# A change to a kernel

A Trainium2 kernel in raw Bass. Each change is traced through the code before it is run; then its result is given, and at the end why.

## The inputs

From the reference program:

~~~python
D_MODEL = 1024
BATCH = 1
SEQ = 256
DEPTH = 1
GRID_W = 64
CTX_LEN = 256
RET_HEADS = 8
RET_QK_DIM = 64
RET_V_DIM = 128
RET_QK_WIDTH = RET_HEADS * RET_QK_DIM
RET_V_WIDTH = RET_HEADS * RET_V_DIM
CHUNK = 128
ROPE_BASE = 10000.0
FOURIER_GROUPS = 4
FOURIER_GROUP_DIM = 128
FOURIER_WIDTH = FOURIER_GROUPS * FOURIER_GROUP_DIM
Q_OFF = 0
K_OFF = Q_OFF + RET_QK_WIDTH
V_OFF = K_OFF + RET_QK_WIDTH
G_OFF = V_OFF + RET_V_WIDTH
F_OFF = G_OFF + RET_V_WIDTH
IN_COLS = F_OFF + FOURIER_WIDTH
N_BRANCHES = 2
FFN_DIM = 2816
CONV_W = 3
N_MOD = 6
EPS = 1e-6
CHUNK_2 = 64
RMS_EPS = 1e-6
RW_HEADS = 8
RW_HEAD_DIM = 64
RW_WIDTH = RW_HEADS * RW_HEAD_DIM
RW_DECAY_LORA = 64
RW_AAA_LORA = 64
RW_GATE_LORA = 128
RW_GN_EPS = 64e-5
ML_HEADS = 4
ML_HEAD_DIM = 128
ML_WIDTH = ML_HEADS * ML_HEAD_DIM
ML_CONV = 4
ML_NORM_EPS = 1e-5
N_BRANCH = 2
PEER_HEADS = 8
PEER_KEYS = 128
PEER_EXPERTS = PEER_KEYS * PEER_KEYS
PEER_QDIM = 256
PEER_HALF = PEER_QDIM // 2
PEER_TOPK = 16
def setup_inputs(seed=0):
    out = dict(first_inputs(seed))
    for name, value in second_inputs(seed + 1).items():
        if name != "x":
            out[name + "_2"] = value
    return out
def setup_inputs(seed=0):
    import zlib
    import numpy as np
    out = dict(_drawn_inputs(seed))
    spreads = {}
    factors = {'b_mod': 2.731,
     'b_branch_gate': 36.556,
     'conv_b': 6.423,
     'norm1_g_2': 2.767,
     'rw_a0_2': 3.164,
     'rw_k_k_2': 64.0,
     'rw_k_a_2': 4.749,
     'rw_gn_w_2': 41.584,
     'rw_gn_b_2': 41.92,
     'ml_conv_q_b_2': 59.304,
     'ml_conv_k_b_2': 63.312,
     'ml_b_i_2': 64.0,
     'ml_norm_w_2': 39.84,
     'gate_b_2': 7.488,
     'norm2_g_2': 25.536,
     'final_g_2': 7.718}
    for name, (base, spread) in spreads.items():
        noise = np.random.default_rng([zlib.crc32(name.encode()), seed]).standard_normal(out[name].shape)
        drawn = base * np.exp(spread * noise) if base else spread * noise
        out[name] = __import__('jax').numpy.asarray(drawn.astype(out[name].dtype))
    for name, factor in factors.items():
        out[name] = (out[name] * factor).astype(out[name].dtype)
    return out
~~~

## The kernel

This version passes the check below. Parts that the changes do not touch are left out, as marked.

~~~python
from contextlib import ExitStack
import numpy as np
import concourse.bass as bass
from concourse import mybir
P = 128
D = 1024
KD = D // P
L = 256
RING = 3
LOOP = 6
F32 = mybir.dt.float32
F32R = mybir.dt.float32r
U32 = mybir.dt.uint32
ALU = mybir.AluOpType
ACT = mybir.ActivationFunctionType
AX = mybir.AxisListType.X
EXP_HALF = float(np.exp(-0.5))
PAGES = [("mod", 8), ("q", 2), ("k", 2), ("v", 4), ("g", 4), ("f", 2), ("bg", 8), ("ro", 4), ("fo", 2),
         ("wo", 4), ("up", 22), ("dn", 11), ("lora", 1), ("rkv", 6), ("mqk", 4), ("mv", 2), ("mo", 2),
         ("gt", 8), ("pm", 2), ("pr", 2), ("w2", 4), ("wq", 8), ("peer", 128)]
PAGE = {}
NPAGES = 0
for _name, _n in PAGES:
    PAGE[_name] = NPAGES
    NPAGES += _n
MOD2 = 16
SPLIT0 = PAGE["q"]
TURNS = [("q", 2), ("k", 4), ("v", 8), ("g", 4), ("f", 2), ("bg", 8), ("ro", 4), ("fo", 4), ("wo", 4), ("up", 22),
         ("dn", 4), ("lora", 1), ("rkv", 6), ("mqk", 4), ("mv", 2), ("mo", 2), ("if", 1), ("gt", 8), ("pm", 4),
         ("pr", 4), ("w2", 4), ("wq", 8), ("peer", 128)]
# ... lines 31 to 49 left out
    at, out = 0, {}
# ... lines 51 to 56 left out
PCONST = [("ident", 128), ("ones", 128), ("bones", 128), ("iota", 128)]
CP, NP_ = widths(PCONST)
SEMS = """acc_free0 acc_free1 x_in mod_used lo_ready fin_out out_dma c_silu stat1 mod2_step mod2_mm w_if_ready const1_in
 decay_exp decay_m ffn_ready gelu_done gated gated_hi x_new mqk_pad bon_in w_exp rk_ready const2_in gram_sb
 p1_mm mt_ready places place_no placed hi_ready g_mm selt_sb piece_used acc_ready hn_mm hn_sq hn_sqmm
# ... lines 62 to 64 left out
 p1_sb x_mm xa_mm lv_sb u0_mm xa_sb s_sb sa_mm sa_sb ds_mm u0_sb y_mm y_sb xs_root x_in_psum subk_in key_sb
 key_mm selt_ready selt_mm oh_ready row_hot g_sb a_ready experts_done ach hn_cs hn_ln hn_root xfin c_in cols_in
 lg_ready root1 hraw h_hi wctx_arg wctx w_q part_hi decay_arg conv_mid conv_u mqk_conv lf_abs lf_ln mqk_taps
 m_arg m_exp zs_ready kk_root scan_done g_arg g_exp row_square fg_in fin_sq fin_root dch h_new part_in up_chain
 a_chain ret_ready mg_ready y_ready mod2_in0 mod2_in1""".split()
def build(nc, t, out):
    with ExitStack() as ctx:
        S = {n: ctx.enter_context(nc.semaphore(n)) for n in dict.fromkeys(SEMS)}
# ... lines 73 to 75 left out
        def place(name, off, shape, dt=F32):
            return nc.alloc_sbuf_tensor_at(name, [P, *shape], dt, offset=B0 + 4 * off)
# ... lines 78 to 90 left out
        def at(off, n, base=arena, **kw):
            v = base[:, off:off + n]
            return v.rearrange(kw.pop("r"), **kw) if kw else v
# ... lines 94 to 98 left out
        iota = pc[:, 384:512]
# ... lines 100 to 105 left out
        def w3(off, a, b=L):
            return arena[:, off:off + a * b].rearrange("p (a b) -> p a b", a=a)
# ... lines 108 to 148 left out
        mod_w = [at(off, 2048) for off in (8704, 10752)]
        mod_sum = [at(off, 2048) for off in (0, 27136)]
# ... lines 151 to 180 left out
        rw_tmp = w3(11776, 4)
        mg2 = w3(2048, 8)
        Xn = at(0, 2048, hx).rearrange("p (n s) -> p n s", n=16)
        XT = at(2048, 2048, hx).rearrange("p (n s) -> p n s", n=16)
        P1 = [at(off, 512).rearrange("p (n s) -> p n s", n=4) for off in (10240, 24352)]
        U0 = at(10752, 1024).rearrange("p (i n) -> p i n", i=2)
        ltmp = w3(23072, 4)
        xat = at(0, 1024, hx).rearrange("p (j i n) -> p j i n", j=4, i=2)
        lv = at(1024, 1024, hx).rearrange("p (i n) -> p i n", i=2)
        m_rows = at(21024, 2048).rearrange("p (r n) -> p r n", r=8)
        m_bc = w3(23072, 4, 512)
        m_e = w3(25120, 2, 512)
        m_p = w3(26144, 2, 512)
        m_dn = w3(27168, 4)
        qP = w3(4096, 16)
        s_sb = at(8192, 4096).rearrange("p (t g n) -> p t g n", t=2, g=16)
# ... lines 197 to 208 stand in the diff
        subk = at(28672, 2048).rearrange("p (g n) -> p g n", g=16)
        G = arena[:, 0:32768].rearrange("p (n e) -> p n e", e=128)
        selT = at(0, 768, late).rearrange("p (c n) -> p c n", c=3)
        row_hot = [v.rearrange("p (n e) -> p n e", n=4) for v in (at(768, 512, late), at(1280, 512, late), row_more, small)]
        gate_banks = (6, 7, 0, 1)
        col_hot = [v.rearrange("p (n e) -> p n e", n=2) for v in (at(1792, 256, late), cols[:, 0:256],
                                                                  pc[:, 0:256])]
        col_hot = [[v[:, 0], v[:, 1]] for v in col_hot] + [[cols[:, 256:384], pc[:, 256:384]]]
        gelu_t = at(0, 512, late).rearrange("p (b n) -> p b n", b=2)
        a_r = late_r[:, 768:1792].rearrange("p (c b n) -> p c b n", c=2, b=2)
        fin = at(0, 2048)
        mod = small[:, 0:96].rearrange("p (m c) -> p m c", c=2)
        csil = small[:, 96:112].rearrange("p (k c) -> p k c", c=2)
        gain = small[:, 112:128].rearrange("p (k c) -> p k c", c=2)
        lgpair = small[:, 128:136]
        lgrow = small[:, 136:152]
# ... lines 225 to 238 left out
        def _(sp):
# ... lines 240 to 246 left out
            for p in range(RING, SPLIT0 + RING):
                sp.wait_ge(S["mod_used"], p - RING + 1)
                page(p)
            rounds = (NPAGES - SPLIT0) // RING - 1
            with sp.Fori(0, rounds) as i:
                for u in range(RING):
                    sp.wait_ge(S["lo_ready"], 2 * RING * i + (2 * u + 2))
                    page(SPLIT0 + RING + u, i)
            for p in range(SPLIT0 + RING + RING * rounds, NPAGES):
                sp.wait_ge(S["lo_ready"], 2 * (p - SPLIT0 - RING) + 2)
# ... lines 257 to 262 left out
        def _(pool):
# ... lines 264 to 278 left out
            def gated_page(u, i=0):
# ... lines 280 to 287 left out
                g.tensor_tensor(lo, v, hi.bitcast(F32), ALU.subtract).then_inc(S["ffn_ready"], 1)
# ... lines 289 to 292 left out
                gated_page(u)
            pool.wait_ge(S["x_new"], 2)
            g.memset(mqk_raw[:, :, 0:3], 0.0).then_inc(S["mqk_pad"], 1)
            flat = "p j (i n) -> p (j i) n"
            pool.wait_ge(S["bon_in"], 1)
            pool.wait_ge(S["w_exp"], 3)
            g.tensor_tensor(kappa, zs[:, 4:8, :], winv, ALU.mult).then_inc(S["rk_ready"], 1)
            g.tensor_tensor(ar2[:, :, 1, :], wcum.rearrange(flat, i=2), zs[:, 0:4, :].rearrange(flat, i=2),
                            ALU.mult).then_inc(S["rk_ready"], 1)
            pool.wait_ge(S["const2_in"], 16)
            pool.wait_ge(S["gram_sb"], 16)
            for lev in range(5):
                m = c2("levels")[:, lev * P:(lev + 1) * P].unsqueeze(1).to_broadcast([P, 4, P])
                for gr in range(4):
                    if lev:
                        pool.wait_ge(S["p1_mm"], 4 * (lev - 1) + gr + 1)
                    g.tensor_tensor(mt[:, 4 * gr:4 * gr + 4, :], gram[:, 4 * gr:4 * gr + 4, 0, :], m,
# ... lines 310 to 330 stand in the diff
                                    piece[:, 0, c % 3].bitcast(F32), ALU.subtract).then_inc(S["lo_ready"], 1)
                if u >= 2:
                    number(u - 2)
            number(6)
            number(7)
        @block.tensor
        def _(pe):
            def piece_of(p):
                return 2 * (p - SPLIT0)
            def three(o, a, b, start, stop, skip=False):
                m = mm(o, a[1], b[0], start=start, stop=False, skip_group_check=skip)
                mm(o, a[0], b[0], start=False, stop=False, skip_group_check=skip)
                mm(o, a[0], b[1], start=False, stop=stop, skip_group_check=skip)
                return m, mm_last[0]
            mm_last = [None]
            def mm(*args, **kw):
                mm_last[0] = nc.tensor.matmul(*args, **kw)
# ... lines 348 to 350 left out
            def piece_in(c, i=0):
                pe.wait_ge(S["lo_ready"], c + 1 + 2 * LOOP * i)
# ... lines 353 to 356 left out
            def wide(p, T, rhs, ctx):
# ... lines 358 to 360 left out
                for s in range(2):
# ... lines 362 to 364 left out
                    for b, lhs in enumerate((h, hctx_r)[:1 + ctx]):
                        for e in range(2):
                            half = slice(e * P, (e + 1) * P)
                            for kk in range(4):
# ... lines 369 to 373 left out
                                first, last = three(ps[:, (T + b) % 2, e * L:(e + 1) * L], a, m_, k == 0 and e == 0, k == 7,
# ... lines 375 to 377 left out
                        if s == 1:
                            last.then_inc(S["acc_ready"], 1)
            def tile_in(k, sem, base, per=1):
                if k % per == 0:
                    pe.wait_ge(S[sem], base + k // per + 1)
            def fm_piece(c, o, rhs, i=0, ready=None):
                piece_in(c, i)
                for k in range(8):
                    if ready:
                        tile_in(k, *ready)
                    first, last = three(o, part(c, k), (rhs[0][:, k, :], rhs[1][:, k, :]), k == 0, k == 7)
                    if k == 0:
                        first.then_inc(S["piece_used"], 1)
                return last
            def fm_page(p, T, rhs, i=0, ready=None):
                turn(T, i)
                for s in range(2):
                    last = fm_piece(piece_of(p) + s, ps[:, T % 2, s * L:(s + 1) * L], rhs, i,
                                    ready if s == 0 else None)
                last.then_inc(S["acc_ready"], 1)
            def fm_pages(name, n, rhs, ready=None):
                rounds = n // LOOP if n >= 2 * LOOP else 0
                if rounds:
                    with pe.Fori(0, rounds) as i:
                        for u in range(LOOP):
                            fm_page(PAGE[name] + u, TURN[name] + u, rhs, i, ready if u == 0 else None)
                for u in range(LOOP * rounds, n):
                    fm_page(PAGE[name] + u, TURN[name] + u, rhs, 0, ready if u == 0 else None)
            def packed(name, T, K, rhs, ready, tiles=8, units=None):
                for n in units or range(tiles * K):
                    c, tile, k = piece_of(PAGE[name]) + n // 8, n // K, n % K
# ... lines 409 to 414 left out
                    first, last = three(ps[:, (T + tile // 2) % 2, (tile % 2) * L:(tile % 2 + 1) * L], part(c, n % 8),
# ... lines 416 to 418 left out
                    if tile % 2 == 1 and k == K - 1:
                        last.then_inc(S["acc_ready"], 1)
            def head_norm(src, sqb, pairs, weights, base, banks, between=None):
# ... lines 422 to 424 left out
                if between:
                    between()
                for q in range(pairs):
                    pe.wait_ge(S["hn_sq"], base + q + 1)
# ... lines 429 to 468 left out
            for u in range(2):
                wide(PAGE["k"] + u, TURN["k"] + 2 * u, h, True)
            for u in range(4):
                wide(PAGE["v"] + u, TURN["v"] + 2 * u, None, True)
# ... lines 473 to 480 left out
            fm_page(PAGE["bg"], TURN["bg"], h)
# ... lines 482 to 489 left out
            for u in range(1, 6):
# ... lines 491 to 493 left out
                fm_page(PAGE["bg"] + u, TURN["bg"] + u, h)
# ... lines 495 to 544 left out
            fm_page(PAGE["bg"] + 6, TURN["bg"] + 6, h)
# ... lines 546 to 550 left out
            fm_page(PAGE["bg"] + 7, TURN["bg"] + 7, h)
# ... lines 552 to 556 left out
            packed("dn", TURN["dn"], 22, ffn_r, ("ffn_ready", 2))
# ... lines 558 to 562 left out
            for u in range(2):
                wide(PAGE["mv"] + u, TURN["mv"] + u, None, False)
# ... lines 565 to 572 left out
            def gate_page(u):
                fm_page(PAGE["gt"] + u, TURN["gt"] + u, h)
# ... lines 575 to 710 left out
            for n in range(4):
                i, r0 = n // 2, (n % 2) * 64
                pe.wait_ge(S["s_sb"], n + 1)
# ... lines 714 to 753 left out
            def key_scores(n):
                T = TURN["wq"] + n
# ... lines 756 to 762 left out
            for n in range(8):
                fm_page(PAGE["wq"] + n, TURN["wq"] + n, h, 0, ("h_new", 16) if n == 0 else None)
# ... lines 765 to 768 left out
            for tt in range(2):
                pe.wait_ge(S["selt_ready"], tt + 1)
                pe.wait_ge(S["placed"], 8)
                for c in range(3):
                    m = nc.tensor.transpose(ps[:, 6 + tt, c * P:(c + 1) * P], selv[:, tt, c, :], ident)
# ... lines 774 to 792 left out
            C0, T0 = piece_of(PAGE["peer"]), TURN["peer"]
# ... lines 794 to 823 left out
        def _(act):
            A = nc.scalar.activation
            steps = [0]
            def ac(ins):
                steps[0] += 1
                ins.then_inc(S["ach"], 1)
                act.wait_ge(S["ach"], steps[0])
            def split(p, i=0):
                for s in range(2):
                    c = 2 * (p - SPLIT0) + s
                    if s == 0:
                        act.wait_ge(loaded[p % RING], 16 * (p // RING + 1 + LOOP // RING * i))
                    if c >= 2 or not isinstance(i, int):
                        act.wait_ge(S["piece_used"], c - 1 + 2 * LOOP * i)
                    A(piece[:, 0, c % 3], ring[:, p % RING, s], ACT.Copy).then_inc(S["hi_ready"], 1)
            def stage(name, n, epilogue=None):
                rounds = n // LOOP if n >= 2 * LOOP else 0
                if rounds:
                    for u in range(LOOP):
                        split(PAGE[name] + u + 1)
                        epilogue(u, 0)
                    with act.Fori(1, rounds) as i:
                        for u in range(LOOP):
                            split(PAGE[name] + u + 1, i)
                            epilogue(u, i)
                for u in range(LOOP * rounds, n):
                    if PAGE[name] + u + 1 < NPAGES:
                        split(PAGE[name] + u + 1)
# ... lines 852 to 856 left out
            def head_norm(src, sqb, pairs, base, banks, n, eps, between=None):
                for q in range(pairs):
                    act.wait_ge(S["hn_cs"], base + q + 1)
                    A(sqb[:, 2 * q:2 * q + 2, :], src[:, 2 * q:2 * q + 2, :], ACT.Square).then_inc(S["hn_sq"], 1)
                if between:
                    between()
                nc.scalar.preload_act_table_set("natural_log_exp_and_others")
                for q in range(pairs):
                    act.wait_ge(S["hn_sqmm"], base + q + 1)
                    A(sqb[:, 2 * q:2 * q + 2, :], ps[:, banks[q], :].rearrange("p (a n) -> p a n", a=2), ACT.Ln,
                      scale=1.0 / n, bias=eps).then_inc(S["hn_ln"], 1)
                for q in range(pairs):
                    act.wait_ge(S["hn_ln"], base + q + 1)
# ... lines 870 to 897 left out
            split(SPLIT0)
# ... lines 899 to 930 left out
            def hi_part(pairs, src, dst, sem, base=0):
                for q in range(pairs):
                    act.wait_ge(S[sem], base + q + 1)
                    A(dst[:, 2 * q:2 * q + 2, :], src[:, 2 * q:2 * q + 2, :], ACT.Copy).then_inc(S["part_hi"], 1)
            bg_sigmoids = sigmoids("bg", gates, "b_bg")
            def bg_page(u):
                split(PAGE["bg"] + u + 1)
                bg_sigmoids(u)
            split(PAGE["bg"] + 1)
# ... lines 940 to 963 left out
            split(PAGE["ro"])
# ... lines 965 to 998 left out
            stage("dn", 11, lambda u, i: x_squares((3, 6, 9).index(u), "dn") if u in (3, 6, 9) else None)
            x_squares(3, "dn")
# ... lines 1001 to 1020 left out
            def gate_page(u):
                split(PAGE["gt"] + u + 1)
# ... lines 1023 to 1098 left out
            head_norm(yT, rw_tmp, 2, 6, (4, 5), 64, eps_gn, lambda: split(PAGE["pm"] + 1))
            split(PAGE["pr"])
# ... lines 1101 to 1110 left out
            def key_evac(n):
                act.wait_ge(S["key_mm"], n + 1)
                A(s_sb[:, :, 2 * n:2 * n + 2, :].rearrange("p t g n -> p t (g n)"),
                  ps[:, 6 + n % 2, :].rearrange("p (t n) -> p t n", t=2), ACT.Copy).then_inc(S["key_sb"], 1)
            def wq_page(u, i):
                evac(TURN["wq"] + u, qP[:, 2 * u:2 * u + 2, :])
                if u >= 1:
                    key_evac(u - 1)
            stage("wq", 8, wq_page)
            key_evac(7)
            for tt in range(2):
                act.wait_ge(S["g_arg"], tt + 1)
                A(selv[:, tt, 2, :], selv[:, tt, 2, :], ACT.Exp).then_inc(S["g_exp"], 1)
# ... lines 1124 to 1132 left out
            def rows(i):
                for b in range(4):
                    r, done = row_hot[b], 2 * i + (b // 2 + 1)
                    if b % 2 == 1:
                        if not isinstance(i, int):
                            act.wait_ge(S["g_mm"], 8 * i + (2 * b - 6))
                        for e in range(4):
                            a = A(r[:, e, :], iota, ACT.Square, scale=-1.0,
# ... lines 1141 to 1144 left out
                    if b % 2 == 1:
                        act.wait_ge(S["row_square"], done)
# ... lines 1147 to 1161 left out
            E0 = PAGE["peer"]
            split(E0 + 1)
            gelu(0)
            gelu(1)
            with act.Fori(0, 126 // LOOP) as i:
                for u in range(LOOP):
                    split(E0 + 2 + u, i)
# ... lines 1169 to 1179 left out
        def _(dve):
            V = nc.vector
            TT, STT, TS = V.tensor_tensor, V.scalar_tensor_tensor, V.tensor_scalar
            steps = [0]
            def dv(ins):
                steps[0] += 1
                ins.then_inc(S["dch"], 1)
                dve.wait_ge(S["dch"], steps[0])
            def split(p, i=0):
                for s in range(2):
                    c = 2 * (p - SPLIT0) + s
                    dve.wait_ge(S["hi_ready"], c + 1 + 2 * LOOP * i)
                    TT(piece[:, 1, c % 3], ring[:, p % RING, s], piece[:, 0, c % 3].bitcast(F32),
                       ALU.subtract).then_inc(S["lo_ready"], 1)
            def stage(name, n, epilogue=None):
                rounds = n // LOOP if n >= 2 * LOOP else 0
                if rounds:
                    with dve.Fori(0, rounds) as i:
                        for u in range(LOOP):
                            split(PAGE[name] + u + 1, i)
                            if epilogue:
                                epilogue(u, i)
                for u in range(LOOP * rounds, n):
                    if PAGE[name] + u + 1 < NPAGES:
                        split(PAGE[name] + u + 1)
# ... lines 1205 to 1207 left out
            def lo_part(pairs, src, dst, sem=None):
                for q in range(pairs):
# ... lines 1210 to 1212 left out
                    ins = TT(dst[1][:, sl, :], src[:, sl, :], dst[0][:, sl, :].bitcast(F32), ALU.subtract)
# ... lines 1214 to 1217 left out
            def head_norm(src, sqb, pairs, base, banks, n, between=None, done=None):
                for q in range(pairs):
                    v = src[:, 2 * q:2 * q + 2, :]
                    dve.wait_ge(S["hn_mm"], base + q + 1)
                    STT(v, ps[:, banks[q], :].rearrange("p (a n) -> p a n", a=2), -1.0 / n, v, ALU.mult,
                        ALU.add).then_inc(S["hn_cs"], 1)
                if between:
                    between()
                for q in range(pairs):
                    v, w = src[:, 2 * q:2 * q + 2, :], sqb[:, 2 * q:2 * q + 2, :]
                    dve.wait_ge(S["hn_root"], base + q + 1)
                    ins = TT(v, v, w, ALU.mult)
                    if done:
                        ins.then_inc(S[done], 1)
                if not done:
                    dv(ins)
            his = [16]
            def x_norm(n, dst, gain, shift=None):
                dve.wait_ge(S["xs_root"], n + 1)
                sem = "xfin" if dst is xres else "hraw"
                for k in range(8):
                    STT(dst[:, k, :], xres[:, k, :], gain[:, k:k + 1], rs, ALU.mult, ALU.mult).then_inc(S[sem], 1)
                if dst is xres:
                    return
                for k in range(8):
                    his[0] += 1
                    dve.wait_ge(S["h_hi"], his[0])
                    STT(h[1][:, k, :], dst[:, k, :], 0.0 if shift is None else mod[:, shift + k, 0:1],
                        h[0][:, k, :].bitcast(F32), ALU.add, ALU.subtract).then_inc(S["h_new"], 1)
            dve.wait_ge(S["lg_ready"], 1)
            dv(TS(small[:, 128:152], small[:, 128:152], -1.0, None, ALU.mult))
            for g in range(4):
                dve.wait_ge(S["mod_used"], 2 * g + 2)
                V.tensor_copy(mrow[0:2, 512 * g:512 * g + 512], ps[0:2, 4 + g, :]).then_inc(S["mrow_sb"], 1)
            split(SPLIT0)
            dve.wait_ge(S["mod_cols"], 1)
            dv(TT(mod[:, 0:16, :], ps[:, 2, 0:32].rearrange("p (m c) -> p m c", c=2),
                  col("b_mod", 0, 16).unsqueeze(2).to_broadcast([P, 16, 2]), ALU.add))
            dv(TS(gain, mod[:, 8:16, :], 1.0, None, ALU.add))
            dv(TT(gain, gain, col("norm1_w", 0, 8).unsqueeze(2).to_broadcast([P, 8, 2]), ALU.mult))
            dve.wait_ge(S["root1"], 1)
            for c in range(2):
                hi, lo = (h, hctx_r)[c]
                for k in range(8):
                    STT((h_tmp, xctx)[c][:, k, :], (xres, xctx)[c][:, k, :], gain[:, k, c:c + 1],
                        rs1[:, c * L:(c + 1) * L], ALU.mult, ALU.mult).then_inc(S["hraw"], 1)
                for k in range(8):
                    dve.wait_ge(S["h_hi"], 8 * c + k + 1)
                    STT(lo[:, k, :], (h_tmp, xctx)[c][:, k, :], mod[:, k, c:c + 1], hi[:, k, :].bitcast(F32), ALU.add,
                        ALU.subtract).then_inc(S["h_ready"], 1)
            stage("q", 2)
            dve.wait_ge(S["const1_in"], 16)
            TT(wctx, c1("pos_ctx", "p (t n) -> p t n", t=2), lgrow.unsqueeze(1).to_broadcast([P, 2, 16]),
               ALU.mult).then_inc(S["wctx_arg"], 1)
            mod2 = [0]
            def mod2_steps(count):
                for _ in range(count):
# ... lines 1275 to 1277 left out
                    if k == 0:
                        ins = TS(acc, w, csil[:, k, 0:1], None, ALU.mult)
                    else:
                        dve.wait_ge(S["mod2_step"], n)
                        ins = STT(acc, w, csil[:, k, 0:1], acc, ALU.mult, ALU.add)
# ... lines 1283 to 1288 left out
            def late_mod(half):
                dve.wait_ge(S["mod2_mm"], half + 1)
                b, c, m = ((2, 32, 16), (7, 0, 32))[half]
                return TT(mod[:, m:m + 16, 0], ps[:, b, c:c + 16], col("b_mod", m, 16), ALU.add)
            late_mod(0)
            stage("f", 2)
            for q in range(4):
                if q == 3:
                    split(PAGE["bg"] + 1)
                cos = c1("cosq" if q < 2 else "cosk").unsqueeze(1).to_broadcast([P, 2, L])
                sin = c1("sinq" if q < 2 else "sink").unsqueeze(1).to_broadcast([P, 2, L])
# ... lines 1300 to 1302 left out
                TT(qk[:, 2 * q:2 * q + 2, :], qk[:, 2 * q:2 * q + 2, :], qraw[:, 2 * q:2 * q + 2, :],
                   ALU.add).then_inc(S["qk_ready"], 1)
            dve.wait_ge(S["wctx"], 1)
            for d, kw in enumerate((kw_f, kw_b)):
                for tt in range(2):
                    w = wctx[:, tt, 8 * d:8 * d + 8].unsqueeze(2).to_broadcast([P, 8, 64])
# ... lines 1309 to 1316 left out
            def decay_arg(n):
                d = decay[:, n % 2, :]
                dv(TS(d, c1("dist_f"), lgrow[:, n:n + 1], None, ALU.mult))
                STT(d, c1("dist_b"), lgrow[:, 8 + n:9 + n], d, ALU.mult, ALU.add).then_inc(S["decay_arg"], 1)
            def bg_page(u):
                split(PAGE["bg"] + u + 1)
            for u in range(1, 6):
                bg_page(u)
                if u == 3:
                    dv(late_mod(1))
                    dv(TS(gain2, mod[:, 32:40, 0], 1.0, None, ALU.add))
# ... lines 1328 to 1339 left out
            for q in range(2):
                dve.wait_ge(S["fourier2"], q + 1)
                V.tensor_copy(zT[:, 2 * q:2 * q + 2, :], ps[:, 6 + q, :].rearrange("p (a n) -> p a n", a=2)).then_inc(S["z_sb"], 1)
# ... lines 1343 to 1350 left out
            split(PAGE["ro"])
            lo_part(4, oT, o_r, "ret_ready")
            def merge_pages(names, pages, first_gate, gate, dst):
                def page_of(b, name):
                    def page(u_, i):
                        turns = 4 // pages[b]
                        for u in range(turns * u_, turns * (u_ + 1)):
# ... lines 1358 to 1364 left out
                            else:
                                TT(g2, v, g2, ALU.mult).then_inc(acc_free[T % 2], 1)
                                dve.wait_ge(acc_free[T % 2], T // 2 + 1)
                                TT(d2, d2, g2, ALU.add).then_inc(S["part_in"], 1)
                    return page
                return [page_of(b, name) for b, name in enumerate(names)]
            def merge(names, pages, gate, dst, dst_r):
                for name, n, page in zip(names, pages, merge_pages(names, pages, (0, 8), gate, dst)):
                    stage(name, n, page)
                lo_part(4, dst, dst_r, "mg_ready")
            def residual(name, gate=None):
                def add(u, i=0):
                    T = TURN[name] + u
                    dve.wait_ge(S["acc_ready"], T + 1)
                    if gate is None:
                        x2 = xres[:, 2 * u:2 * u + 2, :]
                        ins = TT(x2, x2, ps[:, T % 2, :].rearrange("p (a n) -> p a n", a=2), ALU.add)
                    else:
                        for s in range(2):
                            k = 2 * u + s
                            ins = STT(xres[:, k, :], ps[:, T % 2, s * L:(s + 1) * L], mod[:, gate + k, 0:1], xres[:, k, :],
                                      ALU.mult, ALU.add)
                    ins.then_inc(acc_free[T % 2], 1)
                if name == "dn":
                    stage(name, 11, lambda u, i: add((2, 5, 8, 10).index(u)) if u in (2, 5, 8, 10) else None)
                else:
                    stage(name, 4, add)
# ... lines 1392 to 1394 left out
                V.engine_nop().then_inc(S["x_new"], 1)
# ... lines 1396 to 1398 left out
            def conv_page(u, i):
# ... lines 1400 to 1403 left out
                for s in range(2):
                    x, y = ps[:, T % 2, s * L:(s + 1) * L], uav[:, 2 * b + s, :]
                    STT(y[:, 1:], x[:, :L - 1], cols[:, bass.ds(8 * LOOP * i + (c0 + 4 * s), 1)], y[:, 1:], ALU.mult,
                        ALU.add).then_inc(S["up_chain"], 1)
                    dve.wait_ge(S["up_chain"], 2 * n + (s + 1))
                    ins = STT(y[:, :L - 1], x[:, 1:], cols[:, bass.ds(8 * LOOP * i + (c0 + 4 * s + 2), 1)], y[:, :L - 1],
                              ALU.mult, ALU.add)
                    ins.then_inc(S["conv_u"] if s == 0 else acc_free[T % 2], 1)
            stage("up", 22, conv_page)
            residual("dn", 40)
            x_norm(1, xres, col("final_norm_w", 0, 8))
            dve.wait_ge(S["xfin"], 8)
            V.engine_nop().then_inc(S["x_new"], 1)
# ... lines 1417 to 1420 left out
            TT(w_if[1][:], c2("w_if", "p (k c) -> p k c", k=8), w_if[0][:].bitcast(F32), ALU.subtract).then_inc(S["w_if_ready"], 1)
            stage("rkv", 6)
            def token_shift(u, i):
# ... lines 1424 to 1427 left out
                V.tensor_scalar(zd[:, sl, 0], zraw[:, sl, 0], -1.0, None, ALU.mult)
                dv(TT(zd[:, sl, 1:], zraw[:, sl, :L - 1], zraw[:, sl, 1:], ALU.subtract))
                for n in range(*tiles):
                    ins = STT(zs[:, n, :], zd[:, n, :], col("mu", n), zraw[:, n, :], ALU.mult, ALU.add)
# ... lines 1432 to 1436 left out
            def gate_page(u):
                split(PAGE["gt"] + u + 1)
# ... lines 1439 to 1441 left out
            STT(r[:, 2, :], r[:, 1, :], -1.0, r[:, 1, :], ALU.mult, ALU.max).then_inc(S["lf_abs"], 1)
            dv(TS(r[:, 1, :], r[:, 1, :], 0.0, None, ALU.min))
            dv(V.memset(r[:, 7, :], 1.0))
            dve.wait_ge(S["lf_ln"], 1)
            dv(TT(r[:, 3, :], r[:, 1, :], r[:, 2, :], ALU.subtract))
            dv(V.tensor_tensor_scan(r[:, 1, :], r[:, 7, :], r[:, 3, :], 0.0, ALU.mult, ALU.add))
            dv(TT(r[:, 4, :], r[:, 0, :], r[:, 1, :], ALU.subtract))
            dv(V.tensor_tensor_scan(r[:, 5, :], r[:, 4, :], r[:, 4, :], 0.0, ALU.max, ALU.max))
            dv(TT(r[:, 6, :], r[:, 1, :], r[:, 5, :], ALU.add))
            TS(r[:, 6, :], r[:, 6, :], -1.0, 88.0, ALU.mult, ALU.min).then_inc(S["rows_done"], 1)
            gate_page(1)
            cq = COL["cqk"][0]
            for n in range(8):
                dve.wait_ge(S["mqk_conv"], n + 1)
                for tap in range(3):
                    ins = STT(mqk[:, n, :], mqk_raw[:, n, tap:tap + L], cols[:, cq + 5 * n + tap:cq + 5 * n + tap + 1],
                              mqk[:, n, :], ALU.mult, ALU.add)
# ... lines 1459 to 1462 left out
            def m_arg(n):
                dve.wait_ge(S["em_row"], n + 1)
                for st in range(2):
                    ins = TS(m_e[:, n % 2, st * L:(st + 1) * L], m_bc[:, n, 0:L], ucol[:, 4 * st + n:4 * st + n + 1], 0.0,
                             ALU.subtract, ALU.max)
                ins.then_inc(S["m_arg"], 1)
            def m_head(n):
# ... lines 1470 to 1472 left out
                dv(STT(d, den, -1.0, m_bc[:, n, L:2 * L], ALU.mult, ALU.max))
                dv(STT(d, den, 1.0, d, ALU.mult, ALU.max))
                dv(V.reciprocal(d, d))
# ... lines 1476 to 1478 left out
            for n in range(4):
# ... lines 1480 to 1486 left out
                STT(m_p[:, n % 2, :], ps[:, 2 + n % 2, :], 128.0 ** -0.5, m_e[:, n % 2, :], ALU.mult,
# ... lines 1488 to 1496 left out
            for n in range(4):
                ins = STT(so[:, n, :], m_dn[:, n, :], col("ml_norm", n), so[:, n, :], ALU.mult, ALU.mult)
            ins.then_inc(S["ym_ready"], 1)
            dve.wait_ge(S["zs_ready"], 3)
            for m in range(4):
                ins = TS(kk[:, m, :], zs[:, 4 + m, :], col("k_k", m), None, ALU.mult)
# ... lines 1503 to 1506 left out
            dv(TS(lw, lw, -EXP_HALF, None, ALU.mult))
            for m in range(4):
                ins = V.tensor_tensor_scan(cum[:, m, :], c2("scan"), lw[:, m, :], 0.0, ALU.mult, ALU.add)
            dv(ins)
            TT(wprev, cum, lw, ALU.subtract).then_inc(S["scan_done"], 1)
            gate_page(5)
            dve.wait_ge(S["lora_act"], 8)
            for m in range(4):
                ins = TS(bT[:, m, :], aT[:, m, :], -1.0, col("k_a", m), ALU.add, ALU.mult)
            dv(ins)
            dv(STT(zs[:, 4:8, :], bT, 1.0, zs[:, 4:8, :], ALU.add, ALU.mult))
            dv(TT(bon, zs[:, 0:4, :], zs[:, 4:8, :], ALU.mult))
            for m in range(4):
                ins = TS(bon[:, m, :], bon[:, m, :], col("r_k", m), None, ALU.mult)
            ins.then_inc(S["bon_in"], 1)
            for q in range(2):
                dve.wait_ge(S["kk_mm"], q + 1)
                TS(ltmp[:, 2 * q:2 * q + 2, :], ps[:, 2 + q, :].rearrange("p (a n) -> p a n", a=2), 1e-24, None,
# ... lines 1525 to 1535 left out
            STT(ar2[:, :, 0, :], wprev.rearrange(flat, i=2), -1.0, kk.rearrange(flat, i=2), ALU.mult, ALU.mult)
            TT(beta, bT, winv, ALU.mult).then_inc(S["alpha_ready"], 1)
            V.tensor_copy(wend, wcum[:, :, 63::64])
            gate_page(7)
            for n in range(16):
# ... lines 1541 to 1543 left out
                if n % 4 == 3:
                    X4, T4 = Xn[:, n - 3:n + 1, :], XT[:, n - 3:n + 1, :]
                    idb = ident.unsqueeze(1).to_broadcast([P, 4, P])
                    dve.wait_ge(S["l_mm"], g4 + 1)
                    l4 = ps[:, 6:8, 0:256].rearrange("p e (a n) -> p a e n", a=2)
                    dv(TT(X4.rearrange("p (a e) n -> p a e n", a=2), l4,
                          c2("m1").unsqueeze(1).unsqueeze(1).to_broadcast([P, 2, 2, P]), ALU.mult))
                    dve.wait_ge(S["gram_sb"], n + 1)
                    dv(TT(T4, gram[:, n - 3:n + 1, 0, :], c2("m1t").unsqueeze(1).to_broadcast([P, 4, P]), ALU.mult))
                    TT(X4, X4, idb, ALU.add)
                    TT(T4, T4, idb, ALU.add).then_inc(S["x_init"], 1)
            V.memset(states[:, 0], 0.0).then_inc(S["s_sb"], 1)
            for q in range(20):
                g4 = 4 * (q % 4)
                dve.wait_ge(S["x_mm"], q + 1)
                if q < 16:
                    TT(Xn[:, g4:g4 + 4, :], Xn[:, g4:g4 + 4, :], ps[:, 4 + q % 2, :].rearrange("p (a n) -> p a n", a=4), ALU.add)
                TT(XT[:, g4:g4 + 4, :], XT[:, g4:g4 + 4, :], ps[:, 6 + q % 2, :].rearrange("p (a n) -> p a n", a=4),
                   ALU.add).then_inc(S["x_sb"], 1)
            lo_part(2, so, ym_r, "y_ready")
            dve.wait_ge(S["u0_sb"], 2)
            for n in range(4):
# ... lines 1566 to 1569 left out
                TT(sa[rr, i, :].rearrange(by_row, e=2, v=64),
                   ps[rr, 2:4, 256 * c:256 * c + 256].rearrange("p e (j v) -> p e j v", v=64),
                   U0[rr, i, :].rearrange(by_row, e=2, v=64), ALU.add).then_inc(S["sa_sb"], 1)
                if n < 3:
                    dve.wait_ge(S["ds_mm"], n + 1)
                    dv(TT(states[:, n + 1], states[:, n], ps[:, 4 + c, 0:256].rearrange("p (j v) -> p j v", j=4), ALU.add))
                    TT(states[:, n + 1], states[:, n + 1], wend[:, :, n:n + 1].to_broadcast([P, 4, 64]),
                       ALU.mult).then_inc(S["s_sb"], 1)
                    dve.wait_ge(S["s_sb"], n + 2)
            for i in range(2):
                dve.wait_ge(S["y_mm"], i + 1)
                V.tensor_copy(yT[:, :, i * P:(i + 1) * P],
                              ps[:, 6 + i, :].rearrange("p (j n) -> p j n", j=4)).then_inc(S["y_sb"], 1)
            dve.wait_ge(S["y_sb"], 2)
            pm_page, pr_page = merge_pages(("pm", "pr"), (2, 2), (8, 0), gates2, mg2)
            def pm_between():
                split(PAGE["pm"] + 1)
                pm_page(0, 0)
            head_norm(yT, rw_tmp, 2, 6, (2, 3), 64, pm_between)
            for m in range(4):
                ins = TS(yT[:, m, :], yT[:, m, :], col("gn_w", m), col("gn_b", m), ALU.mult, ALU.add)
            dv(ins)
            dv(TT(yT, yT, bon, ALU.add))
            for q in range(2):
                sl = slice(2 * q, 2 * q + 2)
                TT(yT[:, sl, :], yT[:, sl, :], gT[:, sl, :], ALU.mult).then_inc(S["part_in"], 1)
            split(PAGE["pr"])
            lo_part(2, yT, y_r, "y_ready")
            pm_page(1, 0)
            stage("pr", 2, pr_page)
# ... lines 1600 to 1643 stand in the diff
                dve.wait_ge(S["g_exp"], tt + 1)
# ... lines 1645 to 1650 stand in the diff
                        dve.wait_ge(S["g_mm"], 8 * i + (b - 3))
                    if b % 4 == 0:
                        TT(row_hot[b // 2], iota.unsqueeze(1).to_broadcast([P, 4, P]),
                           selT[:, 0, bass.ds(16 * i + 2 * b, 4)].unsqueeze(2).to_broadcast([P, 4, P]), ALU.is_equal)
                    for e in range(2):
                        ins = TS(col_hot[b % 4][e], iota, selT[:, 1, bass.ds(16 * i + (2 * b + e), 1)],
                                 selT[:, 2, bass.ds(16 * i + (2 * b + e), 1)], ALU.is_equal, ALU.mult)
                    ins.then_inc(S["oh_ready"], 1)
            dve.wait_ge(S["selt_sb"], 2)
            onehots(0)
            with dve.Fori(1, L // 16) as i:
                onehots(i)
            dve.wait_ge(S["g_sb"], L // 4)
            def gate(e, i=0):
                T = TURN["peer"] + e
                b = e % 2
                dve.wait_ge(acc_free[T % 2], T // 2 + 1 + LOOP // 2 * i)
                a_t = gelu_t[:, b, :]
                TT(a_t, gelu_t[:, b, :], G[:, :, bass.ds(LOOP * i + e, 1)].rearrange("p n a -> p (n a)"),
                   ALU.mult).then_inc(S["a_chain"], 1)
                dve.wait_ge(S["a_chain"], 2 * e + 1 + 2 * LOOP * i)
                V.tensor_copy(a_r[:, 0, b, :], a_t).then_inc(S["a_chain"], 1)
# ... lines 1673 to 1678 stand in the diff
            with dve.Fori(0, 126 // LOOP) as i:
                for u in range(LOOP):
                    split(E0 + 2 + u, i)
                    gate(2 + u, i)
            dve.wait_ge(S["fg_in"], 16)
            for tt in range(2):
                f = fin[:, tt * 1024:(tt + 1) * 1024]
                dve.wait_ge(S["fin_root"], tt + 1)
                dv(V.reciprocal(fstat[:, 2 + tt:3 + tt], fstat[:, 2 + tt:3 + tt]))
                STT(f.rearrange("p (a n) -> p a n", a=2), ps[:, 2 + 2 * tt:4 + 2 * tt, :], fstat[:, 2 + tt:3 + tt],
                    fgrow.rearrange("p (a n) -> p a n", a=2), ALU.mult, ALU.mult).then_inc(S["fin_out"], 1)
def lay_out(x):
    f = {k: np.asarray(v) for k, v in x.items()}
    def tiles(w, order=None):
        K, M = w.shape
        w = w.reshape(K // P, P, M // P, P).transpose(2, 0, 1, 3)
# ... lines 1695 to 1721 left out
    def column(a):
        return a.reshape(-1, P).T
# ... lines 1724 to 1732 left out
    vals = {
        "b_mod": column(f["b_mod"]), "norm1_w": column(f["norm1_w"]), "b_bg": column(f["b_branch_gate"]),
        "norm2_w": column(f["norm2_w"]), "conv": conv, "final_norm_w": column(f["final_norm_w"]),
        "norm1_g_2": column(f["norm1_g_2"]), "mu": column(f["rw_mu_2"]), "w0": column(f["rw_w0_2"]),
        "a0": column(f["rw_a0_2"]), "k_k": column(f["rw_k_k_2"]), "k_a": column(f["rw_k_a_2"]),
        "r_k": column(f["rw_r_k_2"]), "gn_w": column(f["rw_gn_w_2"]), "gn_b": column(f["rw_gn_b_2"]), "cqk": cqk,
        "ml_norm": column(f["ml_norm_w_2"]), "gate_b": column(f["gate_b_2"]), "norm2_g": column(f["norm2_g_2"]),
        "dec_pair": np.concatenate([column(np.repeat(d, 64)) for d in (df, db)], axis=1),
        "dec_row": full(np.concatenate([df, db]), 16), "if_b": if_b,
        "eps6": np.full((P, 1), 1e-6), "eps_gn": np.full((P, 1), 64e-5), "eps_ml": np.full((P, 1), 1e-5)}
    cols = np.concatenate([vals[n].reshape(P, -1) for n, _ in COLS], axis=1).astype(np.float32)
# ... lines 1744 to 1756 left out
    dn = 2 * np.pi * np.outer(q, q) / P
    ln = 2 * np.pi * np.outer(s, s) / L
# ... lines 1759 to 1764 left out
    k1 = {"cosq": cos / 8, "sinq": sin / 8, "cosk": cos, "sink": sin, "dist_f": np.maximum(dist, 0),
          "dist_b": np.maximum(-dist, 0), "mask12": 1 + (dist == 0),
          "dft_d": np.concatenate([np.cos(dn), np.sin(dn)], axis=1) * scale, "dft_l": dft_l,
# ... lines 1768 to 1777 left out
    kp = {"ident": np.eye(P), "ones": np.ones((P, P)), "bones": same, "iota": np.broadcast_to(q[None], (P, P))}
    def pack(vals, table):
        return np.concatenate([np.asarray(vals[n], np.float32).reshape(P, -1) for n, _ in table], axis=1)
    both = np.stack([f["x"][0], f["ctx"][0]])
    return {
        "stream": stream, "mod2": mod2,
        "xT": both.reshape(2, L, KD, P).transpose(3, 0, 2, 1),
# ... lines 1785 to 1802 left out
~~~

## The check

Each version is built for the chip and then run in the instruction-level simulator with its race detector on. The run must end, and the outputs must be finite and agree with the reference within bounds. A version can fail by a data race, a semaphore race, a deadlock, NaN or inf, wrong values, a read of memory that it has not written, or a refusal by the build. The simulator fills memory that was never written with NaN and refuses most reads of bytes that still belong to an earlier tile.

## Change 1, to the kernel above

~~~diff
--- before.py
+++ after.py
@@ -197,12 +197,13 @@
         topv = at(12288, 512).rearrange("p (t g n) -> p t g n", t=2, g=16)
         topi = at(12800, 512).rearrange("p (t g n) -> p t g n", t=2, g=16)
         topf = at(13312, 512).rearrange("p (t g n) -> p t g n", t=2, g=16)
-        cand = at(13824, 4096).rearrange("p (t g n) -> p t g n", t=2, g=8)
+        cand = at(13824, 448).rearrange("p (s t n) -> p s t n", s=2, t=2)
         best = at(17920, 256).rearrange("p (t g n) -> p t g n", t=2, g=8)
         posi = at(18176, 256).rearrange("p (t g n) -> p t g n", t=2, g=8)
         place_i = at(18432, 64).rearrange("p (c t n) -> p c t n", c=2, t=2).bitcast(U32)
+        place_w = at(18624, 64).rearrange("p (c t n) -> p c t n", c=2, t=2)
         place_eq = [at(off, 1024).rearrange("p (a k j) -> p a k j", a=4, k=16) for off in (19456, 20480)]
-        place_f = at(18496, 64).rearrange("p (c t n) -> p c t n", c=2, t=2)
+        place_f = [at(off, 64).rearrange("p (c t n) -> p c t n", c=2, t=2) for off in (18496, 18560)]
         eqb = at(19456, 2048)
         selv = at(21504, 768).rearrange("p (t c n) -> p t c n", t=2, c=3)
         gsm = at(22272, 64)
@@ -310,21 +311,18 @@
                                     ALU.mult).then_inc(S["mt_ready"], 1)
             def number(hh):
                 pool.wait_ge(S["places"], hh + 1)
-                e4 = [place_eq[hh % 2][:, 2 * c:2 * c + 2] for c in range(2)]
+                e = place_eq[hh % 2]
                 for c in range(2):
-                    g.tensor_tensor(e4[c], e4[c], topf[:, :, 2 * hh + c, :].unsqueeze(2).to_broadcast([P, 2, 16, 16]),
+                    g.tensor_tensor(e[:, 2 * c:2 * c + 2], e[:, 2 * c:2 * c + 2],
+                                    topf[:, :, 2 * hh + c, :].unsqueeze(2).to_broadcast([P, 2, 16, 16]),
                                     ALU.mult).then_inc(S["place_no"], 1)
-                e, steps = place_eq[hh % 2], 5 * hh + 2
+                steps = 5 * hh + 2
                 for m in (8, 4, 2):
                     pool.wait_ge(S["place_no"], steps)
                     g.tensor_tensor(e[:, :, :, 0:m], e[:, :, :, 0:m], e[:, :, :, m:2 * m], ALU.add).then_inc(S["place_no"], 1)
                     steps += 1
-                pool.wait_ge(S["place_no"], steps)
-                for c in range(2):
-                    ins = g.tensor_tensor(selv[:, :, c, 16 * hh:16 * hh + 16], e4[c][:, :, :, 0], e4[c][:, :, :, 1], ALU.add)
-                ins.then_inc(S["placed"], 1)
-                pool.wait_ge(S["placed"], hh + 1)
-            for u in range(8):
+            pool.wait_ge(S["lo_ready"], 2 * (PAGE["wq"] + 2 - SPLIT0))
+            for u in range(1, 8):
                 for c in range(2 * (PAGE["wq"] + u + 1 - SPLIT0), 2 * (PAGE["wq"] + u + 2 - SPLIT0)):
                     pool.wait_ge(S["hi_ready"], c + 1)
                     g.tensor_tensor(piece[:, 1, c % 3], ring[:, (PAGE["wq"] + u + 1) % RING, c % 2],
@@ -1600,44 +1598,93 @@
             lo_part(4, mg2, mg2_r, "mg_ready")
             residual("w2")
             x_norm(3, sq, col("norm2_g", 0, 8))
-            def best16s(srcs, vals, idxs):
-                for v, x in zip(vals, srcs):
-                    ins = V.max(v[:, 0:8], x)
-                dv(ins)
-                for v, x, j in zip(vals, srcs, idxs):
+            split(PAGE["wq"] + 1)
+            def dn(ins):
+                steps[0] += 1
+                ins.then_inc(S["dch"], 1)
+                return steps[0]
+            def after(step):
+                dve.wait_ge(S["dch"], step)
+            def best16(srcs, vals, idxs, between=None):
+                done = [dn(V.max(v[:, 0:8], x)) for v, x in zip(vals, srcs)]
+                if between:
+                    between[0]()
+                for v, x, j, d in zip(vals, srcs, idxs, done):
+                    after(d)
                     V.max_index(j[:, 0:8].bitcast(U32), v[:, 0:8], x)
-                for v, x in zip(vals, srcs):
-                    ins = V.match_replace(x, v[:, 0:8], x, -3.0e38)
-                dv(ins)
-                for v, x in zip(vals, srcs):
-                    ins = V.max(v[:, 8:16], x)
-                dv(ins)
-                for v, x, j in zip(vals, srcs, idxs):
-                    ins = V.max_index(j[:, 8:16].bitcast(U32), v[:, 8:16], x)
-                dv(ins)
-            def select(hh, i=0):
+                if between:
+                    between[1]()
+                done = [dn(V.match_replace(x, v[:, 0:8], x, -3.0e38)) for v, x in zip(vals, srcs)]
+                if between:
+                    between[2]()
+                tops = []
+                for v, x, d in zip(vals, srcs, done):
+                    after(d)
+                    tops.append(dn(V.max(v[:, 8:16], x)))
+                if between:
+                    between[3]()
+                for v, x, j, d in zip(vals, srcs, idxs, tops):
+                    after(d)
+                    last = dn(V.max_index(j[:, 8:16].bitcast(U32), v[:, 8:16], x))
+                return last
+            placed_at = {}
+            def decode(hh):
+                pi, f, w = posi[:, :, hh, :].bitcast(U32), place_f[hh % 2], place_w
+                at_step = {}
+                def shifts():
+                    after(placed_at[hh])
+                    TS(place_i[:, 0], pi, 4, None, ALU.logical_shift_right)
+                    at_step["shift"] = dn(TS(place_i[:, 1], pi, 2, None, ALU.logical_shift_right))
+                def rank():
+                    after(at_step["shift"])
+                    at_step["a"] = dn(STT(f[:, 0], place_i[:, 1], -12.0, place_i[:, 0], ALU.add, ALU.max))
+                def base():
+                    V.tensor_copy(topf[:, :, 2 * hh:2 * hh + 2, :], topi[:, :, 2 * hh:2 * hh + 2, :].bitcast(U32))
+                    after(at_step["a"])
+                    at_step["w"] = dn(TS(w[:, 0], f[:, 0], 4.0, 48.0, ALU.mult, ALU.add))
+                def start():
+                    after(at_step["w"])
+                    at_step["x"] = dn(STT(w[:, 1], f[:, 0], 16.0, w[:, 0], ALU.mult, ALU.min))
+                def column():
+                    after(at_step["x"])
+                    at_step["b"] = dn(TT(f[:, 1], pi, w[:, 1], ALU.subtract))
+                def equal():
+                    if hh >= 2:
+                        dve.wait_ge(S["placed"], hh - 1)
+                    after(at_step["b"])
+                    TT(place_eq[hh % 2], iota[:, 0:16].unsqueeze(1).unsqueeze(1).to_broadcast([P, 4, 16, 16]),
+                       f.rearrange("p c t n -> p (c t) n").unsqueeze(3).to_broadcast([P, 4, 16, 16]),
+                       ALU.is_equal).then_inc(S["places"], 1)
+                return shifts, rank, base, start, column, equal
+            def gather(hh):
+                dve.wait_ge(S["place_no"], 5 * hh + 5)
+                e = place_eq[hh % 2].rearrange("p (c t) k j -> p c t k j", c=2)
+                TT(selv[:, :, 0:2, 16 * hh:16 * hh + 16].rearrange("p t c k -> p c t k"), e[:, :, :, :, 0], e[:, :, :, :, 1],
+                   ALU.add).then_inc(S["placed"], 1)
+            def select(hh):
                 dve.wait_ge(S["key_sb"], hh + 1)
                 both = [(tt, 2 * hh + c) for tt in range(2) for c in range(2)]
-                best16s(*([a[:, tt, g_, :] for tt, g_ in both] for a in (s_sb, topv, topi)))
-                for tt in range(2):
-                    ins = TT(cand[:, tt, hh, :].rearrange("p (a b) -> p a b", a=16),
-                             topv[:, tt, 2 * hh, :].unsqueeze(2).to_broadcast([P, 16, 16]),
-                             topv[:, tt, 2 * hh + 1, :].unsqueeze(1).to_broadcast([P, 16, 16]), ALU.add)
-                dv(ins)
-                best16s(*([a[:, tt, hh, :] for tt in range(2)] for a in (cand, best, posi)))
-                pi = posi[:, :, hh, :].bitcast(U32)
-                TS(place_i[:, 0], pi, 4, None, ALU.logical_shift_right)
-                dv(TS(place_i[:, 1], pi, 15, None, ALU.bitwise_and))
-                V.tensor_copy(topf[:, :, 2 * hh:2 * hh + 2, :], topi[:, :, 2 * hh:2 * hh + 2, :].bitcast(U32))
-                dv(V.tensor_copy(place_f, place_i))
+                earlier = decode(hh - 1) if hh else None
+                best16(*([a[:, tt, g_, :] for tt, g_ in both] for a in (s_sb, topv, topi)), earlier and earlier[:4])
+                if hh:
+                    earlier[4]()
+                cd, u, v = cand[:, hh % 2], topv[:, :, 2 * hh, :], topv[:, :, 2 * hh + 1, :]
+                TT(cd[:, :, 0:64].rearrange("p t (a b) -> p t a b", a=4), u[:, :, 0:4].unsqueeze(3).to_broadcast([P, 2, 4, 16]),
+                   v.unsqueeze(2).to_broadcast([P, 2, 4, 16]), ALU.add)
+                after(dn(TT(cd[:, :, 64:112].rearrange("p t (a b) -> p t a b", a=12),
+                            u[:, :, 4:16].unsqueeze(3).to_broadcast([P, 2, 12, 4]),
+                            v[:, :, 0:4].unsqueeze(2).to_broadcast([P, 2, 12, 4]), ALU.add)))
+                if hh:
+                    earlier[5]()
+                placed_at[hh] = best16([cd[:, tt] for tt in range(2)], [best[:, tt, hh, :] for tt in range(2)],
+                                       [posi[:, tt, hh, :] for tt in range(2)])
                 if hh >= 2:
-                    dve.wait_ge(S["placed"], hh - 1)
-                TT(place_eq[hh % 2], iota[:, 0:16].unsqueeze(1).unsqueeze(1).to_broadcast([P, 4, 16, 16]),
-                   place_f.rearrange("p c t n -> p (c t) n").unsqueeze(3).to_broadcast([P, 4, 16, 16]),
-                   ALU.is_equal).then_inc(S["places"], 1)
-                dve.wait_ge(S["places"], hh + 1)
+                    gather(hh - 2)
             for hh in range(8):
                 select(hh)
+            for step in decode(7):
+                step()
+            gather(6)
             for tt in range(2):
                 gv = selv[:, tt, 2, :].rearrange("p (h k) -> p h k", h=8)
                 TT(gv, best[:, tt], best[:, tt, :, 0:1].to_broadcast([P, 8, 16]), ALU.subtract).then_inc(S["g_arg"], 1)
@@ -1645,6 +1692,7 @@
                 dv(V.tensor_reduce(gsm[:, 0:8], gv, AX, ALU.add))
                 dv(V.reciprocal(gsm[:, 0:8], gsm[:, 0:8]))
                 TT(gv, gv, gsm[:, 0:8].unsqueeze(2).to_broadcast([P, 8, 16]), ALU.mult).then_inc(S["selt_ready"], 1)
+            gather(7)
             def onehots(i):
                 for b in range(8):
                     if not (isinstance(i, int) and b < 4):
@@ -1673,6 +1721,7 @@
                 dve.wait_ge(S["a_chain"], 2 * e + 2 + 2 * LOOP * i)
                 TT(a_r[:, 1, b, :], a_t, a_r[:, 0, b, :].bitcast(F32), ALU.subtract).then_inc(S["a_ready"], 1)
             E0 = PAGE["peer"]
+            dve.wait_ge(S["lo_ready"], 2 * (E0 + 1 - SPLIT0))
             split(E0 + 1)
             gate(0)
             gate(1)
~~~

### Trace

1. Hunks in order.
 - Hunk 1: `cand` becomes 448 words at 13824, with s=2, t=2, n=112. `place_w` is added at 18624..18688. `place_f` becomes two buffers at 18496 and 18560.
 - Hunk 2 (Pool): `number` loses its last add and its `placed` increment and wait. The page loop starts at u=1, behind a wait on `lo_ready`.
 - Hunk 3 (DVE): takes over `split(PAGE["wq"] + 1)`. `best16s` becomes `best16` with `dn`/`after`. `decode` is spread into the next `select`, and `gather` does the last add and increments `placed`.
 - Hunk 4: `gather(7)` follows the softmax loop.
 - Hunk 5: a `lo_ready` wait precedes `split(E0 + 1)`.

2. Layout of hunk 1. `place_i` ends at 18496, `place_f[0]` spans 18496..18560, `place_f[1]` 18560..18624, `place_w` 18624..18688, and `place_eq` begins at 19456. `cand` ends at 14272, inside its old range. No printed buffer of this phase overlaps. Whether an unprinted view covers 18560..18688 is in the omitted lines; nothing printed of this phase puts one there.

3. Do 112 candidates hold the top 16? `topv` is sorted descending, so pair (a,b) is dominated by (a+1)(b+1)-1 others. For a≥4, b≤2 is enough, and four columns are kept; for a<4 all sixteen are kept. Ties favour lower indices, and a dominating pair always has a lower index in both layouts. The cut is exact.

4. Does the decode invert the layout? For p<64, a=p>>4 and b=p-16a. For p≥64, p=48+4a+b, so a=(p>>2)-12.
 - `STT(f[:, 0], place_i[:, 1], -12.0, place_i[:, 0], ALU.add, ALU.max)`: p=0 gives max(-12,0)=0; p=63 gives max(3,3)=3; p=64 gives max(4,4)=4; p=111 gives max(15,6)=15.
 - The base is min(16a, 48+4a): a=3 gives 48, a=4 gives 64 both ways, a=15 gives 108, so p=111 has b=3.
 - The minus 12 on U32 input does not wrap: the Trainium skill's VectorE page says integer operands are converted to fp32 inside the engine. All numbers are small.

5. Shapes. `cd[:, :, 0:64]` views as [P,2,4,16] and `cd[:, :, 64:112]` as [P,2,12,4]; the `u` and `v` broadcasts match. Each operand needs three free dims at most, as does the `l4` multiply in this block. In `gather`, the output is selv [P,t,c,16] permuted to [P,c,t,16], and the input is (c t)=4 split with c outer, [P,2,2,16]. In `number`, `e[:, 2 * c:2 * c + 2]` is c outer too, and `f.rearrange("p c t n -> p (c t) n")` agrees. No operand is in PSUM.

6. `dn` and `after`. Each `dn` adds one to `dch` and returns the running count; `after` waits for it. Can another increment meet the wait early? All `dch` increments come from DVE, whose queue the PSUM page calls strict FIFO, and closures take numbers when issued. `dv` shares `steps`, so the later softmax waits have the right totals.

7. RAW inside `best16`. `max_index` and `match_replace` follow `after(d)` for all first maxima. The second max follows its `match_replace` through `after(d)`, and the second `max_index` follows `tops`. `cand` reads topv only after the last `after(d)` of that loop, so both halves have landed. The cand maxima follow `after(dn(TT(...)))`, whose count follows the first TT on the same queue. The unwaited `max_index` of elements 0:8 precedes counted instructions that are waited before posi or topi is read. Closed.

8. The pipelined decode, hh=1. `earlier=decode(0)`.
 - `shifts` waits `placed_at[0]`, the last posi index. `rank` waits the second shift, `start` waits w, `column` waits x, `equal` waits b.
 - `base` waits a before w0 is computed. The uncounted topf copy precedes the counted w0 write, which `start` waits for, so topf is in place before `places` rises and Pool reads it.
 - topi for head 0 was completed before the cand wait of `select(0)`.
 - Reuse of `place_i` and `place_w`: their readers a, x and b are each waited before the next decode. `place_f[hh%2]` is rewritten two heads later, after `gather` has seen Pool work that followed that `equal`, or after later `dch` waits.

9. Pool counts. `number(hh)` gives 2+3=5 increments of `place_no`, waiting 5hh+2, +3, +4. `gather` waits `5 * hh + 5`, all of them. Head 0: 5; head 3: 20; head 7: 40. The removed Pool wait on `placed` guarded nothing now left on Pool.

10. `place_eq` reuse. `equal` of head 2 runs in `select(3)` and waits `placed` ≥ 1; `gather(0)` ran at the end of `select(2)`. Head 7 waits 6, and gathers 0..5 ran in `select(2)`..`select(7)`. `gather(6)` needs `equal` of 6, run in `select(7)`. `gather(7)` needs the `decode(7)` loop, run before it. Every own-engine wait is satisfied by earlier issue.

11. Could Pool starve the stream, now that `places` comes one select later? `number(u-2)` runs at loop u after the lo parts of page wq+u+1. It needs `equal` of u-2 in `select(u-1)`, hence `key_sb` ≥ u, which is `key_evac(u-1)` in ACT `wq_page(u)`. That needs PE page wq+u and its scores. u=2: lo of wq+2 and wq+3 are already made, so PE passes page wq+2. u=7: `key_sb` 7 needs page wq+7, made at u=6. `number(6)` and `number(7)` follow the last split. The placement of `key_scores` inside the PE loop is left out; even a lag of two pages needs only wq+u+1, already split. DVE's `gather(hh-2)` in `select(hh)` waits Pool at loop hh, whose `hi_ready` comes from ACT and PE, not DVE. No cycle appears.

12. The handover of `split`. Stage "w2" on DVE ends with page w2+4 = wq. DVE then splits wq+1 after `x_norm(3)`, which supplies the `h_new` tiles PE needs to start page wq; ACT's hi for wq+1 needs `piece_used` from that page. The order is sound. Pool waits `2 * (PAGE["wq"] + 2 - SPLIT0)`, exactly the count after page wq+1, then splits wq+2..wq+8=E0. DVE waits `2 * (E0 + 1 - SPLIT0)`, exactly after E0. `lo_ready` increments are therefore totally ordered between the two engines, and no page is split twice or missed.

13. The consumers. The printed PE code has `pe.wait_ge(S["placed"], 8)` beside `selt_ready`, so `gather(7)` after the second `selt_ready` is still seen before the transposes. It writes columns c=0,1; the softmax uses c=2. `best` is complete before the `g_arg` subtraction, since `tops` of `select(7)` were waited.

14. Weighing. No step ends in a fault. The riskiest new access is DVE's reading of Pool's `place_eq` in `gather`, closed by `dve.wait_ge(S["place_no"], 5 * hh + 5)`; the two-engine `lo_ready` handover is closed by its exact count waits. What remains is an unseen view over the new words at 18560..18688. The forecast is that the version passes.

Verdict before the run: it passes the check (chance of passing: 86 in 100).

### Result

The version passed the check.

## Why change 1 passed

A near version was refused by the build:

~~~text
AssertionError: tensor_tensor on nc.gpsimd: is_equal with in0 dt.float32, in1 dt.float32 and out dt.float32 has no Pool-engine datapath: with a floating-point out the Pool engine runs only pow, or add, subtract and mult on floating-point inputs (neuron-cc: NCC_IBIR766 "the Pool engine only supports pow/add/subtract/mult for float TensorTensor", or NCC_IXCG966 / NCC_IXCG083 when in0 is a 32- or 64-bit integer); use nc.vector.tensor_tensor
  line 1839, in kernel: build(nc, t, out)
  line 263, in build: @block.gpsimd
  line 331, in _: number(u - 2)
  line 316, in number: g.tensor_tensor(place_eq[hh % 2], iota[:, 0:16].unsqueeze(1).unsqueeze(1).to_broadcast([P, 4, 16, 16]),
~~~

From that version to this one:

~~~diff
--- before.py
+++ after.py
@@ -312,14 +312,14 @@
             def number(hh):
                 pool.wait_ge(S["places"], hh + 1)
-                if hh >= 2:
-                    pool.wait_ge(S["placed"], hh - 1)
-                g.tensor_tensor(place_eq[hh % 2], iota[:, 0:16].unsqueeze(1).unsqueeze(1).to_broadcast([P, 4, 16, 16]),
-                                place_f[hh % 2].rearrange("p c t n -> p (c t) n").unsqueeze(3).to_broadcast([P, 4, 16, 16]),
-                                ALU.is_equal).then_inc(S["place_no"], 1)
-                pool.wait_ge(S["place_no"], 3 * hh + 1)
+                e = place_eq[hh % 2]
                 for c in range(2):
-                    e2 = place_eq[hh % 2][:, 2 * c:2 * c + 2]
-                    g.tensor_tensor(e2, e2, topf[:, :, 2 * hh + c, :].unsqueeze(2).to_broadcast([P, 2, 16, 16]),
+                    g.tensor_tensor(e[:, 2 * c:2 * c + 2], e[:, 2 * c:2 * c + 2],
+                                    topf[:, :, 2 * hh + c, :].unsqueeze(2).to_broadcast([P, 2, 16, 16]),
                                     ALU.mult).then_inc(S["place_no"], 1)
+                steps = 5 * hh + 2
+                for m in (8, 4, 2):
+                    pool.wait_ge(S["place_no"], steps)
+                    g.tensor_tensor(e[:, :, :, 0:m], e[:, :, :, 0:m], e[:, :, :, m:2 * m], ALU.add).then_inc(S["place_no"], 1)
+                    steps += 1
             pool.wait_ge(S["lo_ready"], 2 * (PAGE["wq"] + 2 - SPLIT0))
             for u in range(1, 8):
@@ -1648,10 +1648,18 @@
                 def column():
                     after(at_step["x"])
-                    TT(f[:, 1], pi, w[:, 1], ALU.subtract).then_inc(S["places"], 1)
-                return shifts, rank, base, start, column
+                    at_step["b"] = dn(TT(f[:, 1], pi, w[:, 1], ALU.subtract))
+                def equal():
+                    if hh >= 2:
+                        dve.wait_ge(S["placed"], hh - 1)
+                    after(at_step["b"])
+                    TT(place_eq[hh % 2], iota[:, 0:16].unsqueeze(1).unsqueeze(1).to_broadcast([P, 4, 16, 16]),
+                       f.rearrange("p c t n -> p (c t) n").unsqueeze(3).to_broadcast([P, 4, 16, 16]),
+                       ALU.is_equal).then_inc(S["places"], 1)
+                return shifts, rank, base, start, column, equal
             def gather(hh):
-                dve.wait_ge(S["place_no"], 3 * hh + 3)
-                V.tensor_reduce(selv[:, :, 0:2, 16 * hh:16 * hh + 16].rearrange("p t c k -> p c t k"),
-                                place_eq[hh % 2].rearrange("p (c t) k j -> p c t k j", c=2), AX, ALU.add).then_inc(S["placed"], 1)
+                dve.wait_ge(S["place_no"], 5 * hh + 5)
+                e = place_eq[hh % 2].rearrange("p (c t) k j -> p c t k j", c=2)
+                TT(selv[:, :, 0:2, 16 * hh:16 * hh + 16].rearrange("p t c k -> p c t k"), e[:, :, :, :, 0], e[:, :, :, :, 1],
+                   ALU.add).then_inc(S["placed"], 1)
             def select(hh):
                 dve.wait_ge(S["key_sb"], hh + 1)
@@ -1667,4 +1675,6 @@
                             u[:, :, 4:16].unsqueeze(3).to_broadcast([P, 2, 12, 4]),
                             v[:, :, 0:4].unsqueeze(2).to_broadcast([P, 2, 12, 4]), ALU.add)))
+                if hh:
+                    earlier[5]()
                 placed_at[hh] = best16([cd[:, tt] for tt in range(2)], [best[:, tt, hh, :] for tt in range(2)],
                                        [posi[:, tt, hh, :] for tt in range(2)])
~~~

The easiest place to break was the split of the place-number work between DVE and Pool. The line that keeps it right is in `equal`: `TT(place_eq[hh % 2], iota[:, 0:16]...` with `ALU.is_equal`, where `TT` is `V.tensor_tensor`, so the comparison runs on VectorE. Pool's `number` keeps only `ALU.mult` and `ALU.add` on float32 views of `place_eq` and `topf`.

The near version had `g.tensor_tensor(place_eq[hh % 2], iota..., ALU.is_equal)` inside `number`, and the build refused exactly that line. The rule comes from the message: in `tensor_tensor` with a floating-point output, Pool runs only pow, or add, subtract and mult on floating-point inputs. From that version to this one the comparison leaves Pool, joins `decode` as a sixth step, and is called by `earlier[5]()`.

The new order also needs its counts. Pool raises `place_no` five times per head (two multiplies, three adds), and `gather` waits `5 * hh + 5` before its last add. `equal` waits `placed` at `hh - 1` before refilling a buffer of two heads earlier. Head 7 waits for 6, and gathers 0 to 5 have run by then.

The trace in hindsight. The forecast was right. Steps 9 and 10 carried it. Recounted: two multiplies and three adds make 5 per head, so head 3 ends at 20 and head 7 at 40. Step 4 holds too: p=111 gives max(27 - 12, 6) = 15, base 108, column 3.

One gap: step 5 checked shapes and that no operand lay in PSUM, but no step tested which operations Pool accepts on float32, the point on which the near version was refused. Step 2 (possible views over 18560 to 18688) and step 11 (placement of `key_scores`) leaned on left-out lines. The pass settles both doubts for the simulator; nothing about the chip is shown, not run there.

To carry over. When elementwise work moves between VectorE and Pool, check each operation and dtype against what Pool accepts: by the message, for `tensor_tensor` with a floating-point output, only pow, or add, subtract and mult on floating-point inputs. Then recount the increments per trip against every wait on that semaphore.
